# A change to a kernel

A Trainium2 kernel in Tile for eight cores. Each change is traced through the code before it is run; then its result is given, and at the end why.

## The inputs

From the reference program:

~~~python
D_MODEL = 1024
BATCH = 1
SEQ = 1024
DEPTH = 1
CHUNK = 64
D_MIX = D_MODEL
RWKV_HEADS = 8
RWKV_HEAD_DIM = 64
RWKV_WIDTH = RWKV_HEADS * RWKV_HEAD_DIM
DECAY_RANK = 64
A_RANK = 64
GATE_RANK = 128
GN_EPS = 64e-5
ATTN_HEADS = 8
ATTN_HEAD_DIM = 64
ATTN_WIDTH = ATTN_HEADS * ATTN_HEAD_DIM
IDX_HEADS = 8
IDX_DIM = 64
MAX_TOPK = 256
Q_BLOCK = 64
REL_BUCKETS = 32
REL_MAX_DISTANCE = 128
D_FF = 4 * D_MODEL
PLE_DIM = 256
NORM_EPS = 1e-6
LN_EPS = 1e-6
NEG_INF = -1e30
RWKV_SPLITS = (RWKV_WIDTH, DECAY_RANK, RWKV_WIDTH, RWKV_WIDTH, A_RANK, GATE_RANK)
RWKV_COLS = sum(RWKV_SPLITS)
DSA_SPLITS = (ATTN_WIDTH, ATTN_WIDTH, ATTN_WIDTH, IDX_HEADS * IDX_DIM, IDX_DIM, IDX_HEADS)
DSA_COLS = sum(DSA_SPLITS)
IN_COLS = RWKV_COLS + DSA_COLS
kernel_name = 'hybrid_rwkv7_dsa_stream_block'
_drawn_inputs = setup_float32
def setup_float32(seed: int = 0) -> dict:
    key = jax.random.key(0)
    ks = iter(jax.random.split(key, 32))
    nrm = lambda shape, s: jax.random.normal(next(ks), shape, jnp.float32) * s
    gain = lambda shape: 1.0 + nrm(shape, 0.05)
    H, N = RWKV_HEADS, RWKV_HEAD_DIM
    return {
        'x': nrm((BATCH, SEQ, D_MODEL), 1.0),
        'p': nrm((DEPTH, BATCH, SEQ, PLE_DIM), 1.0),
        'w_in': nrm((DEPTH, D_MODEL, IN_COLS), D_MODEL ** -0.5),
        'shift_mu': jax.random.uniform(next(ks), (DEPTH, RWKV_COLS), jnp.float32),
        'rwkv_w0': nrm((DEPTH, RWKV_WIDTH), 1.0) - 1.0,
        'rwkv_w2': nrm((DEPTH, DECAY_RANK, RWKV_WIDTH), 0.5 * DECAY_RANK ** -0.5),
        'rwkv_a0': nrm((DEPTH, RWKV_WIDTH), 0.1),
        'rwkv_a2': nrm((DEPTH, A_RANK, RWKV_WIDTH), 0.5 * A_RANK ** -0.5),
        'rwkv_g2': nrm((DEPTH, GATE_RANK, RWKV_WIDTH), GATE_RANK ** -0.5),
        'rwkv_k_k': 0.85 + nrm((DEPTH, RWKV_WIDTH), 0.05),
        'rwkv_k_a': 1.0 + nrm((DEPTH, RWKV_WIDTH), 0.05),
        'rwkv_r_k': nrm((DEPTH, H, N), 0.1),
        'rwkv_ln_g': gain((DEPTH, RWKV_WIDTH)),
        'rwkv_ln_b': nrm((DEPTH, RWKV_WIDTH), 0.02),
        'idx_k_ln_g': gain((DEPTH, IDX_DIM)),
        'idx_k_ln_b': nrm((DEPTH, IDX_DIM), 0.02),
        'rel_bias': nrm((REL_BUCKETS, ATTN_HEADS), 0.5),
        'w_out': nrm((DEPTH, D_MIX, D_MODEL), D_MIX ** -0.5),
        'w_ffn1': nrm((DEPTH, D_MODEL, D_FF), D_MODEL ** -0.5),
        'w_ffn2': nrm((DEPTH, D_FF, D_MODEL), D_FF ** -0.5),
        'w_ple': nrm((DEPTH, PLE_DIM, D_MODEL), PLE_DIM ** -0.5),
        'w_ple_gate': nrm((DEPTH, D_MODEL, D_MODEL), D_MODEL ** -0.5),
        'norm_mix_pre': gain((DEPTH, D_MODEL)),
        'norm_mix_post': gain((DEPTH, D_MODEL)),
        'norm_ffn_pre': gain((DEPTH, D_MODEL)),
        'norm_ffn_post': gain((DEPTH, D_MODEL)),
        'norm_ple_pre': gain((DEPTH, D_MODEL)),
        'norm_ple_post': gain((DEPTH, D_MODEL)),
    }
def setup_float32(seed=0):
    import zlib
    import numpy as np
    out = dict(_drawn_inputs(seed))
    spreads = {}
    factors = {'rwkv_k_k': 19.687,
     'rwkv_ln_b': 4.167,
     'idx_k_ln_g': 2.935,
     'idx_k_ln_b': 19.26,
     'norm_ple_pre': 5.697}
    for name, (base, spread) in spreads.items():
        noise = np.random.default_rng([zlib.crc32(name.encode()), seed]).standard_normal(out[name].shape)
        drawn = base * np.exp(spread * noise) if base else spread * noise
        out[name] = __import__('jax').numpy.asarray(drawn.astype(out[name].dtype))
    for name, factor in factors.items():
        out[name] = (out[name] * factor).astype(out[name].dtype)
    return out
def setup_inputs():
    return {k: jnp.asarray(v).astype(jnp.bfloat16) for k, v in setup_float32(0).items()}
~~~

## The kernel

This version passes the check below. Parts that the changes do not touch are left out, as marked.

~~~python
import math
from contextlib import ExitStack
import ml_dtypes
import numpy as np
import concourse.bass as bass
from concourse import mybir
F32 = mybir.dt.float32
BF = mybir.dt.bfloat16
ACT = mybir.ActivationFunctionType
ALU = mybir.AluOpType
AX = mybir.AxisListType
GROUPS = [list(range(8))]
NEG = -1e30
N_BISECT = 18
C_DECAY = math.exp(-0.5)
def input_shard_spec():
    return {"p": (None, None, ("core_a", "core_b", "hbm"), None)}
def _bucket(rel):
    n = np.abs(rel)
    nf = np.maximum(n, 1).astype(np.float32)
    large = 8 + (np.log(nf / np.float32(8)) / np.float32(math.log(16.0)) * np.float32(8)).astype(np.int32)
    large = np.minimum(large, 15)
    return np.where(rel > 0, 16, 0) + np.where(n < 8, n, large)
def _consts():
    i = np.arange(128)
    s, t = i[:, None], i[None, :]
    ident = (s == t).astype(np.float32)
# ... lines 28 to 31 left out
    flip = (s + t == 127).astype(np.float32)
    cb = np.concatenate([ident, mask_a, mask_l, blk, flip], 1)
    sel = np.zeros((128, 2, 64), np.float32)
    sel[np.arange(64), 0, np.arange(64)] = 1
    sel[64 + np.arange(64), 1, np.arange(64)] = 1
    u = np.arange(384) - 255
    oh = (np.arange(32)[:, None] == _bucket(u)[None, :]).astype(np.float32)
    oh[15] -= 1.0
    return cb.astype(ml_dtypes.bfloat16), sel.reshape(128, 128), oh.astype(ml_dtypes.bfloat16)
def _plan():
    K = 1024
    t = {}
    def d(names, size, a, b, n=1):
        for nm in names.split():
            t[nm] = (-(-size // 32) * 32, a, b, n)
    d("xb", 2 * K, 0, 12)
    d("cb", 1796, 0, 15)
    d("prmT", 256, 0, 15)
    d("mhalf", 64, 0, 15)
    d("rsv rsr", 32, 0, 15, 3)
    d("xh hh junk junk1 hb", 2 * K, 0, 0)
    d("prm", 256, 0, 0)
# ... lines 54 to 62 left out
    d("w2a2 g2", 1024, 0, 6)
    d("sel", 512, 0, 6)
    d("selb", 256, 0, 9)
    d("oh", 768, 0, 6)
    d("tab", 32, 0, 6)
    d("tv", 768, 4, 6)
    d("iln kn kn2 kiT", 256, 0, 1)
    d("lng", 2 * K, 0, 6)
    d("qiT", 1 * K, 1, 3)
    d("dg ki_all", 2 * K, 1, 3)
# ... lines 73 to 103 left out
    d("q0 q1 q2 q3", 1536, 6, 9, 2)
    d("pay rec", 4 * K, 9, 11)
    d("dgw", 2 * K, 9, 9)
    d("R2T", 2 * K, 9, 11)
    d("Hs Hr osq yt", 2 * K, 11, 11)
    d("Hb", 1 * K, 11, 11)
    d("s1 s2 mean msq var", 32, 11, 11)
    d("mix", 2 * K, 11, 12)
    d("wflip", 4 * K, 4, 6)
    d("wb", 4 * K, 4, 11)
    d("bias0 bias1 bias2", 2304, 4, 11)
    d("nl", 4 * K, 11, 11, 2)
# ... lines 116 to 137 left out
    res = {}
    def fit(size, a, b):
        busy = sorted((o, o + s) for (o, s, x, y) in placed if not (y < a or x > b))
        pos = 0
        for lo, hi in busy:
            if lo - pos >= size:
                break
            pos = max(pos, hi)
        return pos
    def put(nm, size, a, b, n):
        o = fit(size * n, a, b)
        assert o + size * n <= cap, (nm, a, b, o, size)
        placed.append((o, size * n, a, b))
        res[nm] = (size, o, n)
# ... lines 152 to 162 left out
_STARTS = {}
def kernel(tc, ins, outs):
    nc = tc.nc
    V, A, P, T, SP = nc.vector, nc.scalar, nc.gpsimd, nc.tensor, nc.sync
    es = ExitStack()
    x_in = ins["x"]
    out = outs[0]
    def mm(o, l, r, start=True, stop=True, **kw):
        return T.matmul(o, lhsT=l, rhs=r, start=start, stop=stop, **kw)
    pid_sp = SP.partition_id()
# ... lines 173 to 175 left out
    class _Tiles:
        def tile(self, shape, dt, name, tag=None, bufs=1):
            size, off, n = plan[tag or name]
            need = int(np.prod(shape[1:])) * (4 if dt == F32 else 2)
            assert need <= size, (name, need, size)
            assert bufs == n, (name, bufs, n)
            kw = dict(tag=tag) if tag else {}
            return pool.tile(list(shape), dt, name=name, bufs=bufs, offset=off, **kw)
    keep = win = mid = tail = wout_p = wf1_p = _Tiles()
    ps = es.enter_context(tc.psum_pool(name="ps", bufs=1))
    def big(name):
        return ps.tile([128, 2, 512], F32, tag="big", bufs=2, name=name)
    def small(name, shape=(128, 512), dt=F32, tag="s"):
        return ps.tile(list(shape), dt, tag=tag, bufs=2 if tag == "s" else 1, name=name)
    def order(later, earlier):
        tc.add_manual_dep(later.ins, earlier.ins.name,
                          mybir.DependencyInfo(mybir.DependencyClass.NoSync, mybir.DependencyReason.SCHED_ONLY),
                          reason="issue order")
    wq = []
    def wdma(o, i, eng=None):
        ins_ = (eng or SP).dma_start(out=o, in_=i)
        if len(wq) >= 2:
            tc.add_manual_dep(ins_.ins, wq[-2].ins.name,
                              mybir.DependencyInfo(mybir.DependencyClass.Sync, mybir.DependencyReason.DATA),
                              reason="two weight loads in flight")
        wq.append(ins_)
    xb = keep.tile([128, 1024], BF, name="xb")
    xh = mid.tile([1, 1024], BF, name="xh")
    SP.dma_start(out=xb[:], in_=x_in[0, bass.ds(pid_sp * 128, 128), :])
    SP.dma_start(out=xh[:], in_=x_in[0, bass.ds((pid_sp * 128 + 1023) % 1024, 1), :])
    cb_np, sel_np, oh_np = _consts()
    NCB = cb_np.shape[1]
    cb = keep.tile([128, NCB], BF, name="cb")
    A.dma_start(out=cb[:], in_=nc.inline_tensor(cb_np, name="cb_c")[:, :])
    prn_ = mid.tile([8, 128], BF, name="prn_")
    A.dma_start(out=prn_[:], in_=ins["norm_mix_pre"][0].rearrange("(a b) -> a b", b=128))
    ident = cb[:, 0:128]
    mask_a = cb[:, 128:640]
    mask_l = cb[:, 640:768]
    blk = cb[:, 768:770]
    flip = cb[:, 770:898]
    w_in = ins["w_in"][0].rearrange("(k p) c -> p k c", p=128)
    wA = win.tile([128, 8, 584], BF, name="wA")
    wB1 = win.tile([128, 8, 1088], BF, name="wB1")
    wB2 = win.tile([128, 8, 704], BF, name="wB2")
    wC1 = win.tile([128, 8, 1024], BF, name="wC1")
    wC2 = win.tile([128, 8, 512], BF, name="wC2")
# ... lines 223 to 226 left out
    w2a2 = mid.tile([128, 512], BF, name="w2a2")
    g2 = mid.tile([128, 512], BF, name="g2")
# ... lines 229 to 234 left out
    postg = keep.tile([128, 3, 1024], BF, name="postg")
    pown = keep.tile([128, 256], BF, name="pown")
    mhalf = keep.tile([128, 16], F32, name="mhalf")
    V.memset(mhalf[:], -0.5)
    one11 = mid.tile([1, 1], BF, name="one11")
    V.memset(one11[:], 1.0)
    flag8 = mid.tile([1, 8], F32, name="flag8")
    V.memset(flag8[:], 1.0)
    V.memset(flag8[:, 0:1], 0.0)
    flag = mid.tile([1, 1], F32, name="flag")
    P.tensor_copy(out=flag[:], in_=flag8[:, bass.ds(pid_p, 1)])
    junk = mid.tile([128, 1024], BF, name="junk")
    last_pow = [None]
    def rstd(ss, n, width, eps, parts=128, mul=1.0):
        v = keep.tile([128, 8], F32, tag="rsv", bufs=3, name="rsv")
        V.tensor_scalar(out=v[0:parts, 0:width], in0=ss, scalar1=mul / n, scalar2=eps, op0=ALU.mult, op1=ALU.add)
        r = keep.tile([128, 8], F32, tag="rsr", bufs=3, name="rsr")
        last_pow[0] = P.tensor_tensor(out=r[0:parts, 0:width], in0=v[0:parts, 0:width], in1=mhalf[0:parts, 0:width], op=ALU.pow)
        return r
    ssx = mid.tile([128, 1], F32, name="ssx")
    A.activation(out=junk[:], in_=xb[:], func=ACT.Square, accum_out=ssx[:])
    rs1 = rstd(ssx[:], 1024, 1, 1e-6)
    hb = mid.tile([128, 1024], BF, name="hb")
    V.tensor_scalar(out=hb[:], in0=xb[:], scalar1=rs1[:, 0:1], scalar2=None, op0=ALU.mult)
    ssh = mid.tile([1, 1], F32, name="ssh")
    junk1 = mid.tile([1, 1024], BF, name="junk1")
    A.activation(out=junk1[:], in_=xh[:], func=ACT.Square, accum_out=ssh[:])
    rsh = rstd(ssh[:], 1024, 1, 1e-6, parts=1)
    pow1 = last_pow[0]
    hh = mid.tile([1, 1024], BF, name="hh")
    V.tensor_scalar(out=hh[:], in0=xh[:], scalar1=rsh[0:1, 0:1], scalar2=flag[:, 0:1], op0=ALU.mult, op1=ALU.mult)
    pn1 = mid.tile([128, 8], F32, name="pn1")
    pp1 = small("pp1", (128, 8), BF)
    T.transpose(pp1[:], prn_[:], ident[0:8, 0:8])
    V.tensor_copy(out=pn1[:], in_=pp1[:])
    hT = mid.tile([128, 8, 129], BF, name="hT")
    pt = small("pt", (128, 8, 128), BF)
    for kt in range(8):
        T.transpose(pt[:, kt, :], hb[:, kt * 128:(kt + 1) * 128], ident)
    V.tensor_tensor(out=hT[:, :, 1:129], in0=pt[:], in1=pn1[:].unsqueeze(2).to_broadcast([128, 8, 128]), op=ALU.mult)
    ph = small("ph", (128, 8))
    for kt in range(8):
        mm(ph[:, kt:kt + 1], hh[:, kt * 128:(kt + 1) * 128], one11[:])
    V.tensor_tensor(out=hT[:, :, 0], in0=ph[:], in1=pn1[:], op=ALU.mult)
    issue = ExitStack()
    issue.enter_context(tc.issue_after(pow1.ins))
    prm = mid.tile([64, 128], BF, name="prm")
    def prow(r, n, src):
        P.dma_start(out=prm[r:r + n, :], in_=src.rearrange("(a b) -> a b", b=128))
    V.memset(prm[:], 0.0)
    mu = ins["shift_mu"][0]
    prow(24, 4, mu[0:512])
    prow(28, 8, mu[576:1600])
    P.dma_start(out=prm[36:37, 0:64], in_=ins["shift_mu"][0:1, 512:576])
    P.dma_start(out=prm[36:37, 64:128], in_=ins["shift_mu"][0:1, 1600:1664])
    prow(37, 1, mu[1664:1792])
    prow(38, 4, ins["rwkv_w0"][0])
    prow(42, 4, ins["rwkv_a0"][0])
    prow(46, 4, ins["rwkv_k_k"][0])
    prow(50, 4, ins["rwkv_k_a"][0])
    prow(54, 4, ins["rwkv_r_k"][0].rearrange("h n -> (h n)"))
    prow(8, 8, ins["norm_ffn_pre"][0])
    prow(16, 8, ins["norm_ple_pre"][0])
    sel = mid.tile([128, 128], F32, name="sel")
    P.dma_start(out=sel[:], in_=nc.inline_tensor(sel_np, name="sel_c")[:, :])
    selb = mid.tile([128, 128], BF, name="selb")
    V.tensor_copy(out=selb[:], in_=sel[:])
    oh = mid.tile([32, 384], BF, name="oh")
    P.dma_start(out=oh[:], in_=nc.inline_tensor(oh_np, name="oh_c")[:, :])
    tab = mid.tile([32, 8], BF, name="tab")
    P.dma_start(out=tab[:], in_=ins["rel_bias"][:, :])
    iln = mid.tile([128, 2, 64], BF, name="iln")
    P.dma_start(out=iln[:, 0, :], in_=ins["idx_k_ln_g"][0].partition_broadcast(128))
    P.dma_start(out=iln[:, 1, :], in_=ins["idx_k_ln_b"][0].partition_broadcast(128))
    lng = mid.tile([128, 2, 512], BF, name="lng")
    P.dma_start(out=lng[:, 0, :], in_=ins["rwkv_ln_g"][0].partition_broadcast(128))
    P.dma_start(out=lng[:, 1, :], in_=ins["rwkv_ln_b"][0].partition_broadcast(128))
    issue.close()
    qiT = mid.tile([128, 4, 128], BF, name="qiT")
# ... lines 314 to 317 left out
    for j in range(4):
        for kt in range(8):
            last_q = mm(pq[:, j, :], wA[:, kt, j * 128:(j + 1) * 128], hT[:, kt, 1:129], start=kt == 0, stop=kt == 7)
    A.activation(out=qiT[:], in_=pq[:], func=ACT.Copy, scale=0.125)
    st6 = mid.tile([128, 6], F32, name="st6")
    V.bn_stats(out=st6[:], in_=pki[:, 0:64])
    mv = mid.tile([128, 2], F32, name="mv")
    V.bn_aggr(out=mv[:], in_=st6[:])
    rki = rstd(mv[:, 1:2], 1.0, 1, 1e-6)
    kn = mid.tile([128, 64], F32, name="kn")
    V.tensor_scalar(out=kn[:], in0=pki[:, 0:64], scalar1=mv[:, 0:1], scalar2=rki[:, 0:1], op0=ALU.subtract, op1=ALU.mult)
    V.tensor_tensor(out=kn[:], in0=kn[:], in1=iln[:, 0, :], op=ALU.mult)
    kn2 = mid.tile([128, 2, 64], BF, name="kn2")
    V.tensor_tensor(out=kn2[:], in0=kn[:].unsqueeze(1).to_broadcast([128, 2, 64]), in1=iln[:, 1:2, :].to_broadcast([128, 2, 64]), op=ALU.add)
    pkT = small("pkT", (128, 128), BF)
    T.transpose(pkT[:], kn2[:].rearrange("p a b -> p (a b)"), ident)
    kiT = mid.tile([128, 128], BF, name="kiT")
    V.tensor_copy(out=kiT[:], in_=pkT[:])
    ki_all = mid.tile([128, 8, 128], BF, name="ki_all")
    with tc.collective(replica_groups=GROUPS, shared_outs=[ki_all[:]], sems=1) as cc:
        (sm,) = cc.sems
        inc = cc.remote_dma_broadcast_einops(ki_all[:], kiT[:], remote_sem=sm, repeat="R p f -> S p R f")
        cc.wait_inc(sm, inc, acquire=[ki_all[:]])
    aw = mid.tile([128, 8], F32, name="aw")
    sg = mid.tile([128, 8], F32, name="sg")
    A.activation(out=aw[:], in_=pki[:, 64:72], func=ACT.Abs, scale=8 ** -0.5)
    A.activation(out=sg[:], in_=pki[:, 64:72], func=ACT.Sign)
    dg = mid.tile([128, 8, 128], BF, name="dg")
    for h in range(8):
        V.tensor_scalar(out=dg[:, h, :], in0=ident, scalar1=sg[:, h:h + 1], scalar2=None, op0=ALU.mult)
    prmT = keep.tile([128, 64], F32, name="prmT")
    pp = small("pp", (128, 64), BF)
    order(T.transpose(pp[:], prm[:], ident[0:64, 0:64]), last_q)
    V.tensor_copy(out=prmT[:], in_=pp[:])
    cm0 = mid.tile([128, 1920], BF, name="cm0")
# ... lines 353 to 356 left out
    cmask = mid.tile([128, 1024], BF, name="cmask")
    P.tensor_copy(out=cmask[:], in_=cm0[:, bass.ds(896 - pid_p * 128, 1024)])
    zs = mid.tile([128, 6, 128], BF, name="zs")
    zrk = mid.tile([128, 8, 128], F32, name="zrk")
    omu = mid.tile([128, 14], F32, name="omu")
    V.tensor_scalar(out=omu[:], in0=prmT[:, 24:38], scalar1=-1.0, scalar2=1.0, op0=ALU.mult, op1=ALU.add)
    cols = []
    for q in range(4):
# ... lines 365 to 371 left out
    for g0 in range(0, 14, 3):
# ... lines 373 to 378 left out
        for n, m in enumerate(idxs):
            zt = mid.tile([128, 128], F32, tag="zt", bufs=4, name="zt")
# ... lines 381 to 385 left out
    S = big("S")
    for h in range(8):
        j, o = h // 2, 64 * (h % 2)
        rl = mid.tile([128, 2, 512], BF, tag="rl", bufs=3, name="rl")
# ... lines 390 to 399 left out
    sc = mid.tile([128, 1024], F32, name="sc")
    smax = mid.tile([128, 1], F32, name="smax")
    smin = mid.tile([128, 1], F32, name="smin")
    V.tensor_reduce(out=smin[:], in_=Sf, axis=AX.X, op=ALU.min)
    V.tensor_tensor_reduce(out=sc[:], in0=Sf, in1=cmask[:], scale=1.0, scalar=-3e38, op0=ALU.add, op1=ALU.max, accum_out=smax[:])
    qT = mid.tile([128, 4, 128], BF, name="qT")
    kv = mid.tile([128, 1024], BF, name="kv")
# ... lines 407 to 410 left out
    A.activation(out=qT[:], in_=pq2[:], func=ACT.Copy, scale=0.125)
# ... lines 412 to 415 left out
    A.copy(out=kv[:, 0:512], in_=pk2[:].rearrange("p a b -> p (a b)"))
    pv2 = small("pv2", (128, 512))
    for kt in range(8):
        mm(pv2[:], hT[:, kt, 1:129], wC2[:, kt, :], start=kt == 0, stop=kt == 7)
    A.copy(out=kv[:, 512:1024], in_=pv2[:])
    kv_all = mid.tile([128, 8, 1024], BF, name="kv_all")
    with tc.collective(replica_groups=GROUPS, shared_outs=[kv_all[:]], sems=1) as cc:
        (sm,) = cc.sems
        inc = cc.remote_dma_broadcast_einops(kv_all[:], kv[:], remote_sem=sm, repeat="R p f -> S p R f")
        cc.wait_inc(sm, inc, acquire=[kv_all[:]])
    ptv = small("ptv", (8, 384))
    mm(ptv[:], tab[:], oh[:])
    tv = mid.tile([8, 384], BF, name="tv")
    V.tensor_copy(out=tv[:], in_=ptv[:])
    scr = es.enter_context(tc.tile_pool(name="scr", bufs=1, space=bass.MemoryType.DRAM)).tile([8, 384], BF, name="scr_t")
    P.dma_start(out=scr[:], in_=tv[:])
    wflip = mid.tile([128, 8, 256], BF, name="wflip")
    s_ap = scr[:]
    P.dma_start(out=wflip[:], in_=bass.AP(s_ap.tensor, s_ap.offset, [[1, 128], [384, 8], [1, 256]]))
    bias = []
    for n in range(3):
        bt = mid.tile([128, 1152], BF, name=f"bias{n}")
        P.memset(bt[:].bitcast(mybir.dt.uint32), 0)
        bias.append(bt)
    wb = mid.tile([128, 8, 256], BF, name="wb")
    for q in range(4):
        pw_ = small("pw_")
        mm(pw_[:], flip, wflip[:, 2 * q:2 * q + 2, :].rearrange("p a b -> p (a b)"))
        A.copy(out=wb[:, 2 * q:2 * q + 2, :].rearrange("p a b -> p (a b)"), in_=pw_[:])
    wout = wout_p.tile([128, 8, 1024], BF, name="wout")
# ... lines 446 to 448 left out
    for c in range(4):
        w = wf1_p.tile([128, 8, 1024], BF, name=f"wf1_{c}")
        wdma(w[:], f1v[:, :, c * 1024:(c + 1) * 1024])
        wf1.append(w)
    tz = mid.tile([128, 128], BF, name="tz")
    A.activation(out=tz[0:64, :], in_=zs[0:64, 4, :], func=ACT.Tanh)
    V.tensor_copy(out=tz[64:128, :], in_=zs[64:128, 4, :])
    sgz = mid.tile([128, 128], BF, name="sgz")
    A.activation(out=sgz[:], in_=zs[:, 5, :], func=ACT.Tanh, scale=0.5)
    V.tensor_scalar(out=sgz[:], in0=sgz[:], scalar1=0.5, scalar2=0.5, op0=ALU.mult, op1=ALU.add)
    hpar = mid.tile([128, 16], F32, name="hpar")
    V.tensor_scalar(out=hpar[:, 0:8], in0=prmT[:, 38:46], scalar1=0.5, scalar2=None, op0=ALU.mult)
    V.tensor_scalar(out=hpar[:, 8:12], in0=prmT[:, 50:54], scalar1=0.5, scalar2=None, op0=ALU.mult)
    V.tensor_scalar(out=hpar[:, 12:16], in0=prmT[:, 50:54], scalar1=-0.5, scalar2=1.0, op0=ALU.mult, op1=ALU.add)
    pu = small("pu", (128, 4, 128))
    for j in range(4):
        mm(pu[:, j, :], w2a2[0:64, j * 128:(j + 1) * 128], tz[0:64, :])
    lw = mid.tile([128, 4, 128], F32, name="lw")
    for j in range(4):
        A.activation(out=lw[:, j, :], in_=pu[:, j, :], func=ACT.Tanh, scale=0.5, bias=hpar[:, j:j + 1])
    V.tensor_scalar(out=lw[:], in0=lw[:], scalar1=-0.5 * C_DECAY, scalar2=-0.5 * C_DECAY, op0=ALU.mult, op1=ALU.add)
# ... lines 470 to 472 left out
    ta = mid.tile([128, 4, 128], F32, name="ta")
    for j in range(4):
        A.activation(out=ta[:, j, :], in_=pa[:, j, :], func=ACT.Tanh, scale=0.5, bias=hpar[:, 4 + j:5 + j])
    kk = mid.tile([128, 4, 128], F32, name="kk")
    V.tensor_tensor(out=kk[:], in0=kT0, in1=prmT[:, 46:50].unsqueeze(2).to_broadcast([128, 4, 128]), op=ALU.mult)
    sq = mid.tile([128, 4, 128], BF, name="sq")
    A.activation(out=sq[:], in_=kk[:], func=ACT.Square)
# ... lines 480 to 482 left out
    ssk = mid.tile([128, 8], F32, name="ssk")
    V.tensor_scalar(out=ssk[:], in0=pss[:], scalar1=1e-24, scalar2=None, op0=ALU.max)
    rn = mid.tile([128, 8], F32, name="rn")
    P.tensor_tensor(out=rn[:], in0=ssk[:], in1=mhalf[:, 0:8], op=ALU.pow)
    rnb = mid.tile([128, 8, 64], BF, name="rnb")
    V.tensor_copy(out=rnb[:], in_=rn[:].unsqueeze(2).to_broadcast([128, 8, 64]))
# ... lines 489 to 491 left out
    V.tensor_tensor(out=kk[:], in0=prn[:], in1=kk[:], op=ALU.mult)
    rm = mid.tile([128, 4, 128], BF, name="rm")
    P.memset(rm[:], 1.0)
    P.memset(rm[:, :, 0:1], 0.0)
    cum = mid.tile([128, 4, 128], F32, name="cum")
    V.tensor_tensor_scan(out=cum[:].rearrange("p a b -> p (a b)"), data0=rm[:].rearrange("p a b -> p (a b)"),
                         data1=lw[:].rearrange("p a b -> p (a b)"), initial=0.0, op0=ALU.mult, op1=ALU.add)
    mc = mid.tile([128, 2, 4], F32, name="mc")
    V.tensor_copy(out=mc[:, 0, :], in_=cum[:, :, 63])
    V.tensor_copy(out=mc[:, 1, :], in_=cum[:, :, 127])
    d1 = mid.tile([128, 4], F32, name="d1")
    V.tensor_tensor(out=d1[:], in0=mc[:, 1, :], in1=mc[:, 0, :], op=ALU.subtract)
    A.activation(out=d1[:], in_=d1[:], func=ACT.Exp)
# ... lines 505 to 507 left out
    dw = mid.tile([64, 2, 4, 2], F32, name="dw")
    A.activation(out=dw[:].rearrange("p a j i -> p i a j"), in_=pm[:].rearrange("p i (a j) -> p i a j", a=2), func=ACT.Exp)
    D2 = dw[:, 0].rearrange("p j i -> p (j i)")
    WC = dw[:, 1].rearrange("p j i -> p (j i)")
    V.tensor_tensor(out=cum[:], in0=cum[:], in1=mc[:, 0, :].unsqueeze(2).to_broadcast([128, 4, 128]), op=ALU.subtract)
    e2 = mid.tile([128, 4, 128], F32, name="e2")
    A.activation(out=e2[:], in_=cum[:], func=ACT.Exp)
    e3 = mid.tile([128, 4, 128], F32, name="e3")
    A.activation(out=e3[:], in_=cum[:], func=ACT.Exp, scale=-1.0)
    V.tensor_tensor(out=lw[:], in0=cum[:], in1=lw[:], op=ALU.subtract)
    e1 = lw
    A.activation(out=e1[:], in_=lw[:], func=ACT.Exp)
    kr = mid.tile([128, 4, 2, 128], BF, name="kr")
    V.tensor_tensor(out=kr[:, :, 0, :], in0=kk[:], in1=e1[:], op=ALU.mult)
    V.tensor_tensor(out=kr[:, :, 1, :], in0=rT, in1=e2[:], op=ALU.mult)
    k2 = mid.tile([128, 4, 128], F32, name="k2")
    for j in range(4):
        V.tensor_scalar(out=k2[:, j, :], in0=ta[:, j, :], scalar1=hpar[:, 8 + j:9 + j], scalar2=hpar[:, 12 + j:13 + j], op0=ALU.mult, op1=ALU.add)
    V.tensor_tensor(out=k2[:], in0=k2[:], in1=kT0, op=ALU.mult)
    V.tensor_scalar(out=ta[:], in0=ta[:], scalar1=0.5, scalar2=0.5, op0=ALU.mult, op1=ALU.add)
    V.tensor_tensor(out=ta[:], in0=ta[:], in1=kk[:], op=ALU.mult)
    bbar = mid.tile([128, 4, 128], BF, name="bbar")
    kbar = mid.tile([128, 4, 128], BF, name="kbar")
    V.tensor_tensor(out=bbar[:], in0=ta[:], in1=e3[:], op=ALU.mult)
    V.tensor_tensor(out=kbar[:], in0=k2[:], in1=e3[:], op=ALU.mult)
    bhat = mid.tile([128, 4, 128], BF, name="bhat")
    khat = mid.tile([128, 4, 128], BF, name="khat")
    d1b = d1[:].unsqueeze(2).to_broadcast([128, 4, 128])
    P.tensor_tensor(out=bhat[:], in0=bbar[:], in1=d1b, op=ALU.mult)
    P.tensor_tensor(out=khat[:], in0=kbar[:], in1=d1b, op=ALU.mult)
    rkp = mid.tile([128, 4, 128], BF, name="rkp")
    P.tensor_tensor(out=rkp[:], in0=rT, in1=k2[:], op=ALU.mult)
    rkc = mid.tile([128, 4, 2], BF, name="rkc")
    V.tensor_tensor(out=rkc[:], in0=blk.unsqueeze(1).to_broadcast([128, 4, 2]), in1=prmT[:, 54:58].unsqueeze(2).to_broadcast([128, 4, 2]), op=ALU.mult)
# ... lines 542 to 544 left out
    bon = mid.tile([128, 8], F32, name="bon")
    V.tensor_copy(out=bon[:], in_=pb[:])
    pg = small("pg")
    mm(pg[:], sgz[:], g2[:])
    gt_ = mid.tile([128, 512], F32, name="gtok")
    A.copy(out=gt_[:], in_=pg[:])
    vtok = mid.tile([128, 512], BF, name="vtok")
    khtok = mid.tile([128, 512], BF, name="khtok")
    nbtok = mid.tile([128, 512], BF, name="nbtok")
    Q = []
    for h2 in range(4):
        Q.append(mid.tile([128, 2, 384], BF, tag=f"q{h2}", bufs=2, name="Q0"))
# ... lines 557 to 560 left out
    V.tensor_copy(out=vtok[:], in_=ptr[:, 0:4, :].rearrange("p a b -> p (a b)"))
    A.copy(out=khtok[:], in_=ptr[:, 4:8, :].rearrange("p a b -> p (a b)"))
# ... lines 563 to 566 left out
    A.mul(out=nbtok[:], in_=ptr2[:, 0:4, :].rearrange("p a b -> p (a b)"), mul=-1.0)
    for j in range(4):
        V.tensor_copy(out=Q[j][:, :, 0:64], in_=ptr2[:, 4 + j, :].rearrange("p (i c) -> p i c", i=2))
    LG = mid.tile([128, 512], F32, name="LG")
    CC = mid.tile([128, 512], F32, name="CC")
    P.tensor_tensor(out=LG[:], in0=lng[:, 0, :], in1=gt_[:], op=ALU.mult)
    V.tensor_tensor(out=CC[:].rearrange("p (h c) -> p h c", h=8), in0=vtok[:].rearrange("p (h c) -> p h c", h=8),
                    in1=bon[:].unsqueeze(2).to_broadcast([128, 8, 64]), op=ALU.mult)
    P.tensor_tensor(out=CC[:], in0=CC[:], in1=lng[:, 1, :], op=ALU.add)
    P.tensor_tensor(out=CC[:], in0=CC[:], in1=gt_[:], op=ALU.mult)
    AM = []
    for h in range(8):
# ... lines 579 to 583 left out
        am = mid.tile([128, 4, 128], BF, name=f"am{h}")
        V.tensor_tensor(out=am[:].rearrange("p a b -> p (a b)"), in0=pA[:].rearrange("p a b -> p (a b)"), in1=mask_a, op=ALU.mult)
        AM.append(am)
    for j in range(4):
# ... lines 588 to 593 left out
        for i in range(2):
            h = 2 * j + i
            mm(pk[:, i, :], AM[h][:, 2, :], vtok[:, h * 64:h * 64 + 64])
        A.copy(out=Q[j][:, :, 64:128], in_=pk[:])
    for lev in range(7):
        for j in range(4):
            pn = big("pn")
            for i in range(2):
                h = 2 * j + i
                q_ = Q[j]
                U = AM[h][:, 0, :] if lev == 0 else q_[:, i, 256:384]
                wid = 256 if lev < 5 else 128
                mm(pn[:, i, 0:wid], U, q_[:, i, 0:wid], start=True, stop=False, skip_group_check=True)
                mm(pn[:, i, 0:128], ident, q_[:, i, 0:128], start=False, stop=True, skip_group_check=True)
                if lev < 6:
                    mm(pn[:, i, 256:384], q_[:, i, 128:256], U, skip_group_check=True)
            nq = mid.tile([128, 2, 384], BF, tag=f"q{j}", bufs=2, name="nq")
            eng = lambda o, i_: A.copy(out=o, in_=i_)
            if lev < 5:
                eng(nq[:], pn[:, :, 0:384])
            elif lev == 5:
                eng(nq[:, :, 0:128], pn[:, :, 0:128])
                eng(nq[:, :, 256:384], pn[:, :, 256:384])
            else:
                eng(nq[:, :, 0:128], pn[:, :, 0:128])
            Q[j] = nq
    pay = mid.tile([64, 8, 128], F32, name="pay")
    R2T = mid.tile([64, 8, 128], BF, name="R2T")
    pO = small("pO", (128, 8, 64), tag="o")
    for hg in range(2):
        pMG = small("pMG", (64, 4, 128))
        for hh_ in range(4):
            h = 4 * hg + hh_
            j, i = h // 2, h % 2
            X = Q[j][:, i, 0:64]
            Y = Q[j][:, i, 64:128]
            cs = slice(h * 64, h * 64 + 64)
            mm(pMG[:, hh_, 0:64], X, nbtok[:, cs])
            mm(pMG[:, hh_, 64:128], khtok[:, cs], vtok[:, cs], start=True, stop=False)
            mm(pMG[:, hh_, 64:128], nbtok[:, cs], Y, start=False, stop=True)
        hs = slice(4 * hg, 4 * hg + 4)
        V.tensor_tensor(out=pay[:, hs, 0:64], in0=pMG[:, :, 0:64], in1=D2[:, hs].unsqueeze(2).to_broadcast([64, 4, 64]), op=ALU.mult)
        A.copy(out=pay[:, hs, 64:128], in_=pMG[:, :, 64:128])
    dgw = mid.tile([64, 8, 64], F32, name="dgw")
    V.tensor_tensor(out=dgw[:], in0=ident[0:64, 0:64].unsqueeze(1).to_broadcast([64, 8, 64]), in1=WC.unsqueeze(2).to_broadcast([64, 8, 64]), op=ALU.mult)
    V.tensor_tensor(out=pay[:, :, 0:64], in0=pay[:, :, 0:64], in1=dgw[:], op=ALU.add)
    rec = mid.tile([64, 8, 128], F32, name="rec")
    with tc.collective(replica_groups=GROUPS, shared_outs=[rec[:]], sems=1) as cc:
        (sm,) = cc.sems
        inc = cc.remote_dma_broadcast_einops(rec[:], pay[:], remote_sem=sm, rearrange="R p S f -> S p R f")
        cc.wait_inc(sm, inc, acquire=[rec[:]])
    for hg in range(2):
        pR = small("pR", (64, 4, 128))
        for hh_ in range(4):
            h = 4 * hg + hh_
            j, i = h // 2, h % 2
            X = Q[j][:, i, 0:64]
# ... lines 651 to 658 left out
    rng = mid.tile([128, 1], F32, name="rng")
    V.tensor_tensor(out=rng[:], in0=smax[:], in1=smin[:], op=ALU.subtract)
    lo0 = mid.tile([128, 1], F32, name="lo0")
    V.scalar_tensor_tensor(out=lo0[:], in0=rng[:], scalar=-(2.0 ** -12), in1=smin[:], op0=ALU.mult, op1=ALU.add)
    rng2 = mid.tile([128, 1], F32, name="rng2")
    V.tensor_scalar(out=rng2[:], in0=rng[:], scalar1=1.0 + 2.0 ** -10, scalar2=1e-30, op0=ALU.mult, op1=ALU.add)
    steps = mid.tile([128, N_BISECT + 2], F32, name="steps")
    pw = mid.tile([128, N_BISECT + 2], F32, name="pw")
# ... lines 667 to 669 left out
    thr = mid.tile([128, 1], F32, tag="thr", bufs=2, name="thr")
    V.tensor_tensor(out=thr[:], in0=lo0[:], in1=steps[:, 1:2], op=ALU.add)
    for i in range(1, N_BISECT + 1):
        cnt = mid.tile([128, 1], F32, tag="cnt", bufs=2, name="cnt")
        bj = mid.tile([128, 1024], BF, tag="bj", bufs=1, name="bj")
        V.tensor_scalar(out=bj[:], in0=sc[:], scalar1=thr[:, 0:1], scalar2=None, op0=ALU.is_ge, op1=ALU.add, accum_out=cnt[:])
        sgn = mid.tile([128, 1], F32, tag="sgn", bufs=2, name="sgn")
        V.tensor_scalar(out=sgn[:], in0=cnt[:], scalar1=255.5, scalar2=0.5, op0=ALU.is_ge, op1=ALU.subtract)
        nthr = mid.tile([128, 1], F32, tag="thr", bufs=2, name="nthr")
        V.scalar_tensor_tensor(out=nthr[:], in0=sgn[:], scalar=steps[:, i:i + 1], in1=thr[:], op0=ALU.mult, op1=ALU.add)
        thr = nthr
    hi = mid.tile([128, 1], F32, name="hi")
    lo = mid.tile([128, 1], F32, name="lo")
    V.tensor_tensor(out=hi[:], in0=thr[:], in1=steps[:, N_BISECT + 1:N_BISECT + 2], op=ALU.add)
    V.tensor_tensor(out=lo[:], in0=thr[:], in1=steps[:, N_BISECT + 1:N_BISECT + 2], op=ALU.subtract)
    gt = mid.tile([128, 1024], BF, name="gt")
    chi = mid.tile([128, 1], F32, name="chi")
    V.tensor_scalar(out=gt[:], in0=sc[:], scalar1=hi[:, 0:1], scalar2=None, op0=ALU.is_ge, op1=ALU.add, accum_out=chi[:])
    eq = mid.tile([128, 1024], BF, name="eq")
    V.tensor_scalar(out=eq[:], in0=sc[:], scalar1=lo[:, 0:1], scalar2=None, op0=ALU.is_ge)
    V.tensor_tensor(out=eq[:], in0=eq[:], in1=gt[:], op=ALU.subtract)
    ones = mid.tile([128, 1], BF, name="ones")
    P.memset(ones[:], 1.0)
    pre = mid.tile([128, 1024], F32, name="pre")
    V.tensor_tensor_scan(out=pre[:], data0=ones[:].to_broadcast([128, 1024]), data1=eq[:], initial=0.0, op0=ALU.mult, op1=ALU.add)
    need = mid.tile([128, 1], F32, name="need")
# ... lines 696 to 698 left out
    madd = mid.tile([128, 1024], BF, name="madd")
    V.tensor_scalar(out=madd[:], in0=eq[:], scalar1=1.0, scalar2=-NEG, op0=ALU.subtract, op1=ALU.mult)
    mix = mid.tile([128, 1024], BF, name="mix")
    pD = small("pD", (128, 8, 64), tag="o2")
    den = mid.tile([128, 8], F32, name="den")
    qk_last, pv_last = [], []
    for h in range(8):
# ... lines 706 to 713 left out
        nl = mid.tile([128, 1024], F32, tag="nl", bufs=2, name="nl")
        nm = mid.tile([128, 1], F32, tag="nm", bufs=2, name="nm")
        V.tensor_tensor_reduce(out=nl[:], in0=pl[:].rearrange("p a b -> p (a b)"), in1=madd[:], scale=-1.0, scalar=3e38,
                               op0=ALU.add, op1=ALU.min, accum_out=nm[:])
        pe = mid.tile([128, 1024], BF, tag="pe", bufs=2, name="pe")
        A.activation(out=pe[:], in_=nl[:], func=ACT.Exp, scale=-1.0, bias=nm[:, 0:1], accum_out=den[:, h:h + 1])
        ppt = small("ppt", (128, 8, 128), BF)
        for kt in range(8):
            T.transpose(ppt[:, kt, :], pe[:, kt * 128:(kt + 1) * 128], ident)
        pT = mid.tile([128, 8, 128], BF, tag="pT", bufs=2, name="pT")
        if h % 2:
            A.copy(out=pT[:], in_=ppt[:])
        else:
            V.tensor_copy(out=pT[:], in_=ppt[:])
        for kt in range(8):
            mm(pD[:, h, :], pT[:, kt, :], kv_all[:, kt, 512 + h * 64:512 + h * 64 + 64], start=kt == 0, stop=kt == 7)
    rden = mid.tile([128, 8], F32, name="rden")
    V.reciprocal(out=rden[:], in_=den[:])
    V.tensor_tensor(out=mix[:, 512:1024].rearrange("p (h c) -> p h c", h=8), in0=pD[:], in1=rden[:].unsqueeze(2).to_broadcast([128, 8, 64]), op=ALU.mult)
    Hs = mid.tile([64, 8, 64], F32, name="Hs")
    V.memset(Hs[:, 0, :], 0.0)
    V.tensor_copy(out=Hs[:, 1, :], in_=rec[:, 0, 64:128])
    for r in range(1, 7):
        pH = small("pH", (64, 64))
        order(mm(pH[:], rec[:, r, 0:64], Hs[:, r, :]), qk_last[r])
        V.tensor_tensor(out=Hs[:, r + 1, :], in0=pH[:], in1=rec[:, r, 64:128], op=ALU.add)
    Hr = mid.tile([64, 8, 64], F32, name="Hr")
    with tc.collective(replica_groups=GROUPS, shared_outs=[Hr[:]], sems=1) as cc:
        (sm,) = cc.sems
        inc = cc.remote_dma_broadcast_einops(Hr[:], Hs[:], remote_sem=sm, rearrange="R p S f -> S p R f")
        cc.wait_inc(sm, inc, acquire=[Hr[:]])
    Hb = mid.tile([64, 8, 64], BF, name="Hb")
    V.tensor_tensor(out=Hb[:], in0=Hr[:], in1=D2.unsqueeze(2).to_broadcast([64, 8, 64]), op=ALU.mult)
    for h in range(8):
        mm(pO[:, h, :], R2T[:, h, :], Hb[:, h, :], start=False, stop=True, skip_group_check=True)
    s1 = mid.tile([128, 8], F32, name="s1")
    V.tensor_reduce(out=s1[:], in_=pO[:], axis=AX.X, op=ALU.add)
    osq = mid.tile([128, 8, 64], F32, name="osq")
    A.activation(out=osq[:], in_=pO[:], func=ACT.Square)
    s2 = mid.tile([128, 8], F32, name="s2")
    V.tensor_reduce(out=s2[:], in_=osq[:], axis=AX.X, op=ALU.add)
    mean = mid.tile([128, 8], F32, name="mean")
    V.tensor_scalar(out=mean[:], in0=s1[:], scalar1=1.0 / 64, scalar2=None, op0=ALU.mult)
    msq = mid.tile([128, 8], F32, name="msq")
    V.tensor_tensor(out=msq[:], in0=mean[:], in1=mean[:], op=ALU.mult)
    var = mid.tile([128, 8], F32, name="var")
# ... lines 760 to 762 left out
    yt = mid.tile([128, 8, 64], F32, name="yt")
# ... lines 764 to 768 left out
    def transposed(src, gcol, name):
        pt_ = small("ptt", (128, 8, 128), BF)
        for kt in range(8):
            T.transpose(pt_[:, kt, :], src[:, kt * 128:(kt + 1) * 128], ident)
        d = keep.tile([128, 8, 128], BF, tag="tT", bufs=2, name=name)
        if gcol is None:
            V.tensor_copy(out=d[:], in_=pt_[:])
        else:
            V.tensor_tensor(out=d[:], in0=pt_[:], in1=prmT[:, gcol:gcol + 8].unsqueeze(2).to_broadcast([128, 8, 128]), op=ALU.mult)
        return d
# ... lines 779 to 782 left out
    wple = tail.tile([128, 2, 1024], BF, name="wple")
# ... lines 784 to 786 left out
    for c in range(4):
        w = tail.tile([128, 8, 1024], BF, name=f"wf2_{c}")
        wdma(w[:], f2v[:, c * 8:(c + 1) * 8, :])
        wf2.append(w)
    wgate = tail.tile([128, 8, 1024], BF, name="wgate")
    wdma(wgate[:], ins["w_ple_gate"][0].rearrange("(k p) c -> p k c", p=128))
    def post(pso, xin, gi, xout):
        pf = pso[:].rearrange("p a b -> p (a b)")
        jk = tail.tile([128, 1024], BF, tag="jk", bufs=1, name="jk")
        ss = tail.tile([128, 1], F32, tag="ss", bufs=2, name="ss")
        A.activation(out=jk[:], in_=pf, func=ACT.Square, accum_out=ss[:])
        r = rstd(ss[:], 1024, 1, 1e-6)
        tmp = tail.tile([128, 1024], F32, tag="tmp", bufs=1, name="tmp")
        V.scalar_tensor_tensor(out=tmp[:], in0=pf, scalar=r[:, 0:1], in1=postg[:, gi, :], op0=ALU.mult, op1=ALU.mult)
        V.tensor_tensor(out=xout[:], in0=tmp[:], in1=xin[:], op=ALU.add)
    def prenorm(xin):
        jk = tail.tile([128, 1024], BF, tag="jk", bufs=1, name="jk")
        ss = tail.tile([128, 1], F32, tag="ss", bufs=2, name="ss")
        A.activation(out=jk[:], in_=xin[:], func=ACT.Square, accum_out=ss[:])
        r = rstd(ss[:], 1024, 1, 1e-6)
        hn = tail.tile([128, 1024], BF, tag="hn", bufs=1, name="hn")
        V.tensor_scalar(out=hn[:], in0=xin[:], scalar1=r[:, 0:1], scalar2=None, op0=ALU.mult)
        return hn
# ... lines 810 to 813 left out
    x2 = tail.tile([128, 1024], F32, name="x2")
# ... lines 815 to 820 left out
    pT_ = tail.tile([128, 2, 128], BF, name="pT_")
    V.tensor_copy(out=pT_[:], in_=pTp[:])
    ple = tail.tile([128, 1024], F32, name="ple")
# ... lines 824 to 828 left out
    pf2 = ps.tile([128, 2, 512], F32, tag="big", bufs=2, name="pf2")
    fT = []
    for c in range(4):
        r1 = tail.tile([128, 1024], BF, tag="r1", bufs=2, name="r1")
# ... lines 833 to 840 left out
        f = tail.tile([128, 8, 128], BF, name=f"fT{c}")
# ... lines 842 to 848 left out
    x3 = tail.tile([128, 1024], F32, name="x3")
# ... lines 850 to 856 left out
    th = tail.tile([128, 1024], F32, name="th")
    A.activation(out=th[:], in_=pgt[:].rearrange("p a b -> p (a b)"), func=ACT.Tanh, scale=0.5)
    V.scalar_tensor_tensor(out=th[:], in0=th[:], scalar=1.0, in1=ple[:], op0=ALU.add, op1=ALU.mult)
    jk = tail.tile([128, 1024], BF, tag="jk", bufs=1, name="jk")
    ss = tail.tile([128, 1], F32, tag="ss", bufs=2, name="ss")
    A.activation(out=jk[:], in_=th[:], func=ACT.Square, scale=0.5, accum_out=ss[:])
    r3 = rstd(ss[:], 1024, 1, 1e-6)
    r3h = tail.tile([128, 1], F32, name="r3h")
    V.tensor_scalar(out=r3h[:], in0=r3[:, 0:1], scalar1=0.5, scalar2=None, op0=ALU.mult)
    V.scalar_tensor_tensor(out=th[:], in0=th[:], scalar=r3h[:, 0:1], in1=postg[:, 2, :], op0=ALU.mult, op1=ALU.mult)
    fin = tail.tile([128, 1024], BF, name="fin")
    V.tensor_tensor(out=fin[:], in0=th[:], in1=x3[:], op=ALU.add)
    every = tail.tile([128, 8, 1024], BF, name="every")
    with tc.collective(replica_groups=GROUPS, shared_outs=[every[:]], sems=1) as cc:
        (sm,) = cc.sems
        inc = cc.remote_dma_broadcast_einops(every[:], fin[:], remote_sem=sm, repeat="R p f -> S p R f")
        cc.wait_inc(sm, inc, acquire=[every[:]])
    SP.dma_start(out=out[0].rearrange("(r p) f -> p r f", p=128), in_=every[:])
    es.close()
~~~

## The check

Each version is built for the chip and then run in the instruction-level simulator with its race detector on. The run must end, and the outputs must be finite and agree with the reference within bounds. A version can fail by a data race, a semaphore race, a deadlock, NaN or inf, wrong values, a read of memory that it has not written, or a refusal by the build. The simulator fills memory that was never written with NaN and refuses most reads of bytes that still belong to an earlier tile. Tile gives a tile its slot at its first write; tiles of one tag take their slots in the order in which the code first writes them, while other ready work may be reordered; a deadlock over slots is found when the kernel is built.

## Change 1, to the kernel above

~~~diff
--- before.py
+++ after.py
@@ -50,7 +50,7 @@
     d("mhalf", 64, 0, 15)
     d("rsv rsr", 32, 0, 15, 3)
     d("xh hh junk junk1 hb", 2 * K, 0, 0)
-    d("prm", 256, 0, 0)
+    d("prm", 256, 0, 1)
     d("one11 flag8 flag ssx ssh", 32, 0, 0)
     d("prn_", 256, 0, 0)
     d("pn1", 32, 0, 0)
@@ -109,7 +109,7 @@
     d("Hb", 1 * K, 11, 11)
     d("s1 s2 mean msq var", 32, 11, 11)
     d("mix", 2 * K, 11, 12)
-    d("wflip", 4 * K, 4, 6)
+    d("wflip", 4 * K, 4, 9)
     d("wb", 4 * K, 4, 11)
     d("bias0 bias1 bias2", 2304, 4, 11)
     d("nl", 4 * K, 11, 11, 2)
@@ -232,6 +232,20 @@
     wdma(wC1[:, :, 512:1024], w_in[:, :, 2304:2816])
     wdma(wC2[:], w_in[:, :, 2816:3328])
     wdma(wC1[:, :, 0:512], w_in[:, :, 1792:2304])
+    prm = mid.tile([64, 128], BF, name="prm")
+    def prow(r, n, src):
+        P.dma_start(out=prm[r:r + n, :], in_=src.rearrange("(a b) -> a b", b=128))
+    V.memset(prm[0:8, :], 0.0)
+    mu = ins["shift_mu"][0]
+    iln = mid.tile([128, 2, 64], BF, name="iln")
+    P.dma_start(out=iln[:, 0, :], in_=ins["idx_k_ln_g"][0].partition_broadcast(128))
+    P.dma_start(out=iln[:, 1, :], in_=ins["idx_k_ln_b"][0].partition_broadcast(128))
+    prow(24, 4, mu[0:512])
+    prow(28, 8, mu[576:1600])
+    P.dma_start(out=prm[36:37, 0:64], in_=ins["shift_mu"][0:1, 512:576])
+    P.dma_start(out=prm[36:37, 64:128], in_=ins["shift_mu"][0:1, 1600:1664])
+    prow(37, 1, mu[1664:1792])
+    last_early = P.dma_start(out=prm[38:42, :], in_=ins["rwkv_w0"][0].rearrange("(a b) -> a b", b=128))
     postg = keep.tile([128, 3, 1024], BF, name="postg")
     pown = keep.tile([128, 256], BF, name="pown")
     mhalf = keep.tile([128, 16], F32, name="mhalf")
@@ -276,40 +290,6 @@
     for kt in range(8):
         mm(ph[:, kt:kt + 1], hh[:, kt * 128:(kt + 1) * 128], one11[:])
     V.tensor_tensor(out=hT[:, :, 0], in0=ph[:], in1=pn1[:], op=ALU.mult)
-    issue = ExitStack()
-    issue.enter_context(tc.issue_after(pow1.ins))
-    prm = mid.tile([64, 128], BF, name="prm")
-    def prow(r, n, src):
-        P.dma_start(out=prm[r:r + n, :], in_=src.rearrange("(a b) -> a b", b=128))
-    V.memset(prm[:], 0.0)
-    mu = ins["shift_mu"][0]
-    prow(24, 4, mu[0:512])
-    prow(28, 8, mu[576:1600])
-    P.dma_start(out=prm[36:37, 0:64], in_=ins["shift_mu"][0:1, 512:576])
-    P.dma_start(out=prm[36:37, 64:128], in_=ins["shift_mu"][0:1, 1600:1664])
-    prow(37, 1, mu[1664:1792])
-    prow(38, 4, ins["rwkv_w0"][0])
-    prow(42, 4, ins["rwkv_a0"][0])
-    prow(46, 4, ins["rwkv_k_k"][0])
-    prow(50, 4, ins["rwkv_k_a"][0])
-    prow(54, 4, ins["rwkv_r_k"][0].rearrange("h n -> (h n)"))
-    prow(8, 8, ins["norm_ffn_pre"][0])
-    prow(16, 8, ins["norm_ple_pre"][0])
-    sel = mid.tile([128, 128], F32, name="sel")
-    P.dma_start(out=sel[:], in_=nc.inline_tensor(sel_np, name="sel_c")[:, :])
-    selb = mid.tile([128, 128], BF, name="selb")
-    V.tensor_copy(out=selb[:], in_=sel[:])
-    oh = mid.tile([32, 384], BF, name="oh")
-    P.dma_start(out=oh[:], in_=nc.inline_tensor(oh_np, name="oh_c")[:, :])
-    tab = mid.tile([32, 8], BF, name="tab")
-    P.dma_start(out=tab[:], in_=ins["rel_bias"][:, :])
-    iln = mid.tile([128, 2, 64], BF, name="iln")
-    P.dma_start(out=iln[:, 0, :], in_=ins["idx_k_ln_g"][0].partition_broadcast(128))
-    P.dma_start(out=iln[:, 1, :], in_=ins["idx_k_ln_b"][0].partition_broadcast(128))
-    lng = mid.tile([128, 2, 512], BF, name="lng")
-    P.dma_start(out=lng[:, 0, :], in_=ins["rwkv_ln_g"][0].partition_broadcast(128))
-    P.dma_start(out=lng[:, 1, :], in_=ins["rwkv_ln_b"][0].partition_broadcast(128))
-    issue.close()
     qiT = mid.tile([128, 4, 128], BF, name="qiT")
     pq = small("pq", (128, 4, 128), tag="o")
     pki = small("pki", (128, 72), tag="o2")
@@ -324,13 +304,14 @@
     mv = mid.tile([128, 2], F32, name="mv")
     V.bn_aggr(out=mv[:], in_=st6[:])
     rki = rstd(mv[:, 1:2], 1.0, 1, 1e-6)
+    pow_ki = last_pow[0]
     kn = mid.tile([128, 64], F32, name="kn")
     V.tensor_scalar(out=kn[:], in0=pki[:, 0:64], scalar1=mv[:, 0:1], scalar2=rki[:, 0:1], op0=ALU.subtract, op1=ALU.mult)
     V.tensor_tensor(out=kn[:], in0=kn[:], in1=iln[:, 0, :], op=ALU.mult)
     kn2 = mid.tile([128, 2, 64], BF, name="kn2")
     V.tensor_tensor(out=kn2[:], in0=kn[:].unsqueeze(1).to_broadcast([128, 2, 64]), in1=iln[:, 1:2, :].to_broadcast([128, 2, 64]), op=ALU.add)
     pkT = small("pkT", (128, 128), BF)
-    T.transpose(pkT[:], kn2[:].rearrange("p a b -> p (a b)"), ident)
+    last_q = T.transpose(pkT[:], kn2[:].rearrange("p a b -> p (a b)"), ident)
     kiT = mid.tile([128, 128], BF, name="kiT")
     V.tensor_copy(out=kiT[:], in_=pkT[:])
     ki_all = mid.tile([128, 8, 128], BF, name="ki_all")
@@ -345,10 +326,30 @@
     dg = mid.tile([128, 8, 128], BF, name="dg")
     for h in range(8):
         V.tensor_scalar(out=dg[:, h, :], in0=ident, scalar1=sg[:, h:h + 1], scalar2=None, op0=ALU.mult)
+    issue = ExitStack()
+    issue.enter_context(tc.issue_after(pow_ki.ins))
+    prow(42, 4, ins["rwkv_a0"][0])
+    prow(46, 4, ins["rwkv_k_k"][0])
+    prow(50, 4, ins["rwkv_k_a"][0])
+    prow(54, 4, ins["rwkv_r_k"][0].rearrange("h n -> (h n)"))
+    prow(8, 8, ins["norm_ffn_pre"][0])
+    prow(16, 8, ins["norm_ple_pre"][0])
+    oh = mid.tile([32, 384], BF, name="oh")
+    P.dma_start(out=oh[:], in_=nc.inline_tensor(oh_np, name="oh_c")[:, :])
+    tab = mid.tile([32, 8], BF, name="tab")
+    P.dma_start(out=tab[:], in_=ins["rel_bias"][:, :])
+    sel = mid.tile([128, 128], F32, name="sel")
+    P.dma_start(out=sel[:], in_=nc.inline_tensor(sel_np, name="sel_c")[:, :])
+    selb = mid.tile([128, 128], BF, name="selb")
+    V.tensor_copy(out=selb[:], in_=sel[:])
+    lng = mid.tile([128, 2, 512], BF, name="lng")
+    P.dma_start(out=lng[:, 0, :], in_=ins["rwkv_ln_g"][0].partition_broadcast(128))
+    P.dma_start(out=lng[:, 1, :], in_=ins["rwkv_ln_b"][0].partition_broadcast(128))
+    issue.close()
     prmT = keep.tile([128, 64], F32, name="prmT")
     pp = small("pp", (128, 64), BF)
-    order(T.transpose(pp[:], prm[:], ident[0:64, 0:64]), last_q)
-    V.tensor_copy(out=prmT[:], in_=pp[:])
+    order(T.transpose(pp[:, 0:58], prm[0:58, :], ident[0:58, 0:58]), last_q)
+    V.tensor_copy(out=prmT[:, 0:58], in_=pp[:, 0:58])
     cm0 = mid.tile([128, 1920], BF, name="cm0")
     P.memset(cm0[:, 0:960], 0.0)
     P.memset(cm0[0:64, 960:1920], NEG)
@@ -437,11 +438,6 @@
         bt = mid.tile([128, 1152], BF, name=f"bias{n}")
         P.memset(bt[:].bitcast(mybir.dt.uint32), 0)
         bias.append(bt)
-    wb = mid.tile([128, 8, 256], BF, name="wb")
-    for q in range(4):
-        pw_ = small("pw_")
-        mm(pw_[:], flip, wflip[:, 2 * q:2 * q + 2, :].rearrange("p a b -> p (a b)"))
-        A.copy(out=wb[:, 2 * q:2 * q + 2, :].rearrange("p a b -> p (a b)"), in_=pw_[:])
     wout = wout_p.tile([128, 8, 1024], BF, name="wout")
     wdma(wout[:], ins["w_out"][0].rearrange("(k p) c -> p k c", p=128))
     wf1 = []
@@ -604,7 +600,7 @@
                 U = AM[h][:, 0, :] if lev == 0 else q_[:, i, 256:384]
                 wid = 256 if lev < 5 else 128
                 mm(pn[:, i, 0:wid], U, q_[:, i, 0:wid], start=True, stop=False, skip_group_check=True)
-                mm(pn[:, i, 0:128], ident, q_[:, i, 0:128], start=False, stop=True, skip_group_check=True)
+                neu_mm = mm(pn[:, i, 0:128], ident, q_[:, i, 0:128], start=False, stop=True, skip_group_check=True)
                 if lev < 6:
                     mm(pn[:, i, 256:384], q_[:, i, 128:256], U, skip_group_check=True)
             nq = mid.tile([128, 2, 384], BF, tag=f"q{j}", bufs=2, name="nq")
@@ -617,6 +613,11 @@
             else:
                 eng(nq[:, :, 0:128], pn[:, :, 0:128])
             Q[j] = nq
+    wb = mid.tile([128, 8, 256], BF, name="wb")
+    for q in range(4):
+        pw_ = small("pw_")
+        order(mm(pw_[:], flip, wflip[:, 2 * q:2 * q + 2, :].rearrange("p a b -> p (a b)")), neu_mm)
+        A.copy(out=wb[:, 2 * q:2 * q + 2, :].rearrange("p a b -> p (a b)"), in_=pw_[:])
     pay = mid.tile([64, 8, 128], F32, name="pay")
     R2T = mid.tile([64, 8, 128], BF, name="R2T")
     pO = small("pO", (128, 8, 64), tag="o")
@@ -730,18 +731,19 @@
     rden = mid.tile([128, 8], F32, name="rden")
     V.reciprocal(out=rden[:], in_=den[:])
     V.tensor_tensor(out=mix[:, 512:1024].rearrange("p (h c) -> p h c", h=8), in0=pD[:], in1=rden[:].unsqueeze(2).to_broadcast([128, 8, 64]), op=ALU.mult)
-    Hs = mid.tile([64, 8, 64], F32, name="Hs")
-    V.memset(Hs[:, 0, :], 0.0)
-    V.tensor_copy(out=Hs[:, 1, :], in_=rec[:, 0, 64:128])
-    for r in range(1, 7):
-        pH = small("pH", (64, 64))
-        order(mm(pH[:], rec[:, r, 0:64], Hs[:, r, :]), qk_last[r])
-        V.tensor_tensor(out=Hs[:, r + 1, :], in0=pH[:], in1=rec[:, r, 64:128], op=ALU.add)
-    Hr = mid.tile([64, 8, 64], F32, name="Hr")
-    with tc.collective(replica_groups=GROUPS, shared_outs=[Hr[:]], sems=1) as cc:
-        (sm,) = cc.sems
-        inc = cc.remote_dma_broadcast_einops(Hr[:], Hs[:], remote_sem=sm, rearrange="R p S f -> S p R f")
-        cc.wait_inc(sm, inc, acquire=[Hr[:]])
+    with tc.high_priority():
+        Hs = mid.tile([64, 8, 64], F32, name="Hs")
+        V.memset(Hs[:, 0, :], 0.0)
+        V.tensor_copy(out=Hs[:, 1, :], in_=rec[:, 0, 64:128])
+        for r in range(1, 7):
+            pH = small("pH", (64, 64))
+            order(mm(pH[:], rec[:, r, 0:64], Hs[:, r, :]), qk_last[r])
+            V.tensor_tensor(out=Hs[:, r + 1, :], in0=pH[:], in1=rec[:, r, 64:128], op=ALU.add)
+        Hr = mid.tile([64, 8, 64], F32, name="Hr")
+        with tc.collective(replica_groups=GROUPS, shared_outs=[Hr[:]], sems=1) as cc:
+            (sm,) = cc.sems
+            inc = cc.remote_dma_broadcast_einops(Hr[:], Hs[:], remote_sem=sm, rearrange="R p S f -> S p R f")
+            cc.wait_inc(sm, inc, acquire=[Hr[:]])
     Hb = mid.tile([64, 8, 64], BF, name="Hb")
     V.tensor_tensor(out=Hb[:], in0=Hr[:], in1=D2.unsqueeze(2).to_broadcast([64, 8, 64]), op=ALU.mult)
     for h in range(8):
~~~

### Trace

1. The hunks, in order.
 - `_plan`: `prm` lives 0..1 instead of 0..0, and `wflip` 4..9 instead of 4..6.
 - Early block: `prm`, `prow`, a memset of rows 0 to 7 only, the `iln` loads, rows 24 to 41 of `prm`, and a new name `last_early`.
 - The old block under `issue_after(pow1.ins)` is removed.
 - `pow_ki` is taken after `rki`, and `last_q` is rebound to the `pkT` transpose.
 - Late block under `issue_after(pow_ki.ins)`: rows 42 to 57 and 8 to 23 of `prm`, then `oh`, `tab`, `sel`, `selb`, `lng`. The `pp` transpose and its copy shrink to 58 rows and columns.
 - The `wb` loop (PSUM tag "s", four `pw_` tiles) moves behind the seven-level loop, ordered after `neu_mm`.
 - The `Hs`/`pH`/`Hr` block goes under `tc.high_priority()`.

2. Is every row of `prm` that the transpose reads written? The memset gives 0..7. `prow(8, 8, ...)` gives 8..15 and `prow(16, 8, ...)` 16..23. `prow(24, 4, ...)` gives 24..27 and `prow(28, 8, ...)` 28..35. Row 36 comes in two halves, columns 0:64 and 64:128. Then come 37, `prm[38:42, :]`, 42..45, 46..49, 50..53 and 54..57. The union is 0..57 with all 128 columns. Rows 58..63 are never written, and `prm[0:58, :]` does not read them. Source sizes agree: `mu[0:512]` is 4 rows, `mu[576:1600]` is 1024 values or 8 rows, and `rwkv_w0` is 512 values or 4 rows.

3. Does anything read `prmT` columns 58..63, which are now unwritten? The printed reads are 24:38, 38:46, 46:50, 50:54, 54:58 and `gcol:gcol + 8`. The calls that give `gcol` are left out. The 8-row norm gains sit at 8 and 16, which give 8:16 and 16:24; a read past 58 would have met only zeros before, so no gain column lies there.

4. Is the 58-row transpose legal? The input is [58, 128], the identity `ident[0:58, 0:58]`, and the output `pp[:, 0:58]` is [128, 58] in BF. All start at partition 0. The Trainium skill's PSUM page says that a transpose of 2-byte elements writes two slots as one 4-byte word, and that an odd count zeroes the half-word after the last element. Here 58 is even, the step is one and the start is aligned, so each element lands at its own address. The copy `prmT[:, 0:58]` reads exactly those columns.

5. Can the early writes to `prm` collide with each other or with the memset? The memset covers partitions 0..7 and each DMA covers other rows. The late DMAs write 42..57 and 8..23, also disjoint. The transpose reads all of them and comes after them in code, so Tile's access tracking gives it the waits for every DMA. The removed full memset took with it only its write-after-write waits against the DMAs, and with disjoint rows nothing needs those.

6. Is `prm` kept long enough? It is first written near the start and read after `dg`. The plan puts `dg` and `ki_all` in 1..3 and `prm` now in 0..1. `fit` counts a placement as busy unless `y < a or x > b`, so `prm` shares no bytes with tiles that start at 1. A tile that starts at 2 or later may take its bytes once the transpose is done, and the transpose depends on no such tile. `iln` was already 0..1 and is read by `kn` and `kn2`. The growth is 256 bytes over one phase.

7. Does `issue_after(pow_ki.ins)` make a cycle? It orders the late Pool DMAs after the power op of `rki`. That op needs `mv`, then `st6`, `pki` and `hT`, and finally the first power op. None of these reads `oh`, `tab`, `sel`, `lng` or a late row of `prm`. `V.tensor_copy(out=selb[:], ...)` is on another engine, so it gets its edge through `sel` alone. `issue` is closed before `prmT`. `last_q` now names a TensorE transpose whose inputs, `kn2` and `iln`, do not lead to `prmT`, and in tag "s" `pkT` precedes `pp`. The order edge agrees with the tag order.

8. Is a moved tile read before its new write? `iln` is now written first of all. `oh` and `tab` are read at `ptv`, and `lng` at `LG`. `sel` and `selb` have no printed reader between the old and the new place; the left-out lines 314 to 317 set up `pq`, `pki` and the matmul of `pki`. `pow1` and `last_early` are bound but not needed. `pow_ki` is taken directly after `rki`, so `last_pow[0]` is the right instruction.

9. The `wb` move. `wflip` is filled by its DMA and now read after the seven-level loop. Its span is 4..9, and `q0..q3` end at 9, so 9 covers the new read. `pay`, `rec`, `R2T` and `dgw` start at 9 and therefore do not share its bytes. `wb` itself keeps 4..11. The printed uses between the old and new place name other tiles, and the bias additions belong to the attention heads, whose lines 706 to 713 are left out. An earlier read of the name `wb` would fail in Python, but the neighbouring left-out lines build `pa`, `pA`, `ptr` and the like.

10. Space: `wflip` adds 4096 bytes over phases 7 to 9. `put` asserts against `cap`, but most of `_plan` and `cap` are left out, so no total can be formed. `wb` and the biases already occupy those phases. The residual risk is a refused plan.

11. PSUM slots for `pw_`: each is [128, 512] fp32, one 2 KiB bank, tag "s" with two slots. On the four trips, `pw_` 0 and 1 take the two slots after the small tiles that the code writes before them; `pw_` 2 waits for the `A.copy` of `pw_` 0, and 3 for that of 1. Then `pMG` follows. The last `neu_mm` is level 6, j = 3, i = 1. Its chain uses `pn` in tag "big" and the `q` tiles, and needs no later "s" tile. ScalarE's `A.copy` into `nq` comes before in code and does not wait on `wb`. No loop of waits forms.

12. High priority: could a pulled-forward `pH` take an "s" slot out of turn? Tiles of one tag are first written in code order, so `pH` for r = 1 follows `ppt` of head 7. For r = 1, `order(..., qk_last[1])` is then already met; r = 3 and r = 6 are the same. Each `pH` is freed by the add into `Hs[:, r + 1, :]`, which needs only `rec` and `pH`. With r = 6 it writes row 7, so rows 0..7 are all written before the broadcast.

13. `V.memset(Hs[:, 0, :], 0.0)` needs no data, so priority may lift it early. Could it claim bytes that an earlier-phase tile has yet to take? `Hs` is 11..11, at bytes which earlier phases may own. The same memset was already free of data inputs at normal priority, and VectorE idles at the start while `xb` loads. That does not prove the ordering under a raised priority. The given rule speaks of one tag, so it does not by itself exclude a slot deadlock, though none is shown.

14. The collective: `Hr` depends on `Hs`, `Hs` on `rec`, and `rec` on its own `wait_inc`, so the fourth broadcast cannot send before the third has been received. Each collective takes its own `sems=1`. The plan is the same on all cores, so `Hr` lies at the same offset. Raised priority adds no increment to any semaphore, and `acquire=[Hr[:]]` still precedes `Hb`.

15. Weighing. No unwritten byte, illegal operand or cycle follows from the printed lines. Of the possible faults, a plan refusal over 4096 bytes would be met first, then a slot deadlock from the prioritised `Hs`. The riskiest new access is the late read of `wflip`, closed by `d("wflip", 4 * K, 4, 9)`; next is the short transpose, closed by its 58 written rows. The forecast is that the version passes.

Verdict before the run: it passes the check (chance of passing: 77 in 100).

### Result

The version passed the check.

## Why change 1 passed

A near version deadlocked:

~~~text
concourse.bass_interp.DeadlockException: Deadlock detected!
Tile dgw_1175 (needed by I-1176, InstTensorTensor from kernel.py::639) is waiting for a slot of tag 'offset=42528 bytes=2048 bufs=1 align_bytes=32' of pool 'sb' (bufs=1); live tiles on the bytes of that tag's free slots: wflip_644.
Tile wple_1715 (needed by I-1716, InstDMACopy from kernel.py::196) is waiting for a slot of tag 'offset=4640 bytes=4096 bufs=1 align_bytes=32' of pool 'sb' (bufs=1); live tiles on the bytes of that tag's free slots: kv_all_631.
[cut]
~~~

From that version to this one:

~~~diff
--- before.py
+++ after.py
@@ -110,5 +110,5 @@
     d("s1 s2 mean msq var", 32, 11, 11)
     d("mix", 2 * K, 11, 12)
-    d("wflip", 4 * K, 4, 6)
+    d("wflip", 4 * K, 4, 9)
     d("wb", 4 * K, 4, 11)
     d("bias0 bias1 bias2", 2304, 4, 11)
~~~

The place most easily broken is the moved reader of `wflip`. Change 1 puts the `wb` loop, with `mm(pw_[:], flip, wflip[:, 2 * q:2 * q + 2, :]...)`, behind the seven-level loop and orders it after `neu_mm`, while the `q` tiles live until phase 9.

The plan assigns byte offsets by declared phases, and `fit` treats a span as free outside them. With `d("wflip", 4 * K, 4, 6)`, the near version let `dgw` (9..9) overlap `wflip`. Its message shows this: `dgw_1175` waits for the 2048 bytes at offset 42528, whose live tile is `wflip_644`. The slot of `wflip` frees only after its last reader here, so `dgw` waited for the late read of `wflip` by the `wb` loop. That wait alone is not a cycle, since the loop stands before `dgw` in the code. What kept the read from running is not printed: the message is cut, and its second line, `wple_1715` waiting for `kv_all_631`, does not name it. The one line that differs shows that the short span made the deadlock.

`d("wflip", 4 * K, 4, 9)` makes `dgw`, `pay`, `rec` and `R2T`, all starting at 9, conflict in `fit` with `wflip`, so none shares its bytes. The rule comes from the code of `fit` and the slot messages: where a tile's declared span ends before its last reader, a later tile may be placed on its bytes, and that tile's first write then waits for that reader, which can deadlock. The space also sufficed, as `put` did not assert.

`prm` got the same care, 0..1, and its 58 written rows are the only ones read.

On a chip. No chip run of this version is shown, and a pass in the simulator leaves that open.

The trace in hindsight. Step 9 decided it: it tied the late read of `wflip` to 4..9 and named `dgw` among the tiles starting at 9, the very pair of the near message. Two wordings are inexact. Step 5 says that the full memset took away only its waits, while it had also written rows 58 to 63, as step 2 implies. Step 7 calls `iln` an input of the `pkT` transpose, which reads `kn2` and `ident`; `iln` reaches it only through `kn2`. Step 10's doubt about the plan's space and step 13's doubt about an early `Hs` memset are both settled by the pass for this build. Step 3's claim on `prmT` columns rested on left-out calls of `transposed`, step 8's on left-out lines 314 to 317, and step 9's on guesses about lines 706 to 713.

To carry over. When a reader moves later in a kernel whose tiles have hand-declared lifetimes, check that the declared span reaches the new last read, and list the tiles that start within the gap.
